# A change to a kernel

A Trainium2 kernel in raw Bass. Each change is traced through the code before it is run; then its result is given, and at the end why.

## The inputs

From the reference program:

~~~python
D_MODEL = 1024
BATCH = 1
SEQ = 256
DEPTH = 2
CTX_LEN = 256
GRID_W = 64
N_EVEN = (DEPTH + 1) // 2
N_ODD = DEPTH // 2
EPS = 1e-6
MLA_HEADS = 8
QK_NOPE = 64
QK_ROPE = 32
QK_HEAD = QK_NOPE + QK_ROPE
V_HEAD = 64
Q_LORA = 384
KV_LORA = 256
ROPE_BASE = 10000.0
Q_BLOCK = 128
FNET_GROUPS = 4
FNET_GROUP_W = 128
FNET_W = FNET_GROUPS * FNET_GROUP_W
CONF_GROUPS = 4
CONF_W = 512
CONF_WIDTH = 31
SC_W = 512
SC_WIDTH = 3
D_FF = -(-8 * D_MODEL // (3 * 256)) * 256
EVEN_KV_END = Q_LORA + KV_LORA + QK_ROPE
EVEN_IN = EVEN_KV_END + FNET_W
EVEN_MIX = MLA_HEADS * V_HEAD + FNET_W
ODD_IN = 2 * CONF_W + 3 * SC_W
ODD_MIX = CONF_W + SC_W
DEPTH_2 = 1
N_MIXERS = 2
N_MOD = 6
NORM_EPS = 1e-6
NA_HEADS = 16
NA_HEAD_DIM = D_MODEL // NA_HEADS
NA_WIN_H = 8
NA_WIN_W = 16
HY_FILTER_WIDTH = 64
HY_EMB_DIM = 33
HY_BANDS = (HY_EMB_DIM - 1) // 2
HY_SHORT_WIDTH = 3
HY_DECAY_TARGET = 1e-2
HY_SHORT_DECAY_PCT = 0.3
HY_LONG_DECAY_PCT = 1.5
D_FF_2 = 2816
FFN_CONV_WIDTH = 3
def setup_inputs(seed=0):
    out = dict(first_inputs(seed))
    for name, value in second_inputs(seed + 1).items():
        if name != "x":
            out[name + "_2"] = value
    return out
def setup_inputs(seed=0):
    import zlib
    import numpy as np
    out = dict(_drawn_inputs(seed))
    spreads = {}
    factors = {'ctx': 4.611,
     'a_q_ln_g': 8.0,
     'a_kv_ln_g': 8.0,
     'a_w_uq': 2.678,
     'a_w_uk': 2.957,
     'a_q_norm_g': 8.0,
     'a_k_norm_g': 8.0,
     'b_conf_dw_b': 8.0,
     'b_conf_ln_g': 7.388,
     'b_conf_ln_b': 8.0,
     'l0_norm1_2': 8.0,
     'l0_na_q_gain_2': 8.0,
     'l0_na_k_gain_2': 8.0,
     'l0_na_rpb_2': 8.0,
     'l0_ffn_conv_b_2': 31.669,
     'l0_norm2_2': 8.0}
    for name, (base, spread) in spreads.items():
        noise = np.random.default_rng([zlib.crc32(name.encode()), seed]).standard_normal(out[name].shape)
        drawn = base * np.exp(spread * noise) if base else spread * noise
        out[name] = jnp.asarray(drawn.astype(out[name].dtype))
    for name, factor in factors.items():
        out[name] = (out[name] * factor).astype(out[name].dtype)
    return out
~~~

## The kernel

This version passes the check below. Parts that the changes do not touch are left out, as marked.

~~~python
import math
from contextlib import ExitStack
import numpy as np
import concourse.bass as bass
from concourse import mybir
P = 128
D = 1024
KT = D // P
T = 256
F_FF = 2816
FT = F_FF // P
EPS = 1e-6
LAYERS = 3
MODS = 6 * KT
MLA_H, NOPE, ROPE_D, QK, VH = 8, 64, 32, 96, 64
QL_T, KVL_T, FN_T = 3, 2, 4
CONF_K, SC_K, CG = 31, 3, 4
NA_H, NA_D, GRID_W, WIN = 16, 64, 64, 16
ROWS = T // GRID_W
TOEP = 2 * GRID_W - 1
DRS = 2 * ROWS - 1
MASKED = -1e30
BLK = KT * P
RING = 6
AGRP = 4
# ... lines 26 to 30 left out
W_IN0, N_IN0 = 0, 10
W_UQ, N_UQ = 10, 3
W_UK, W_UV, W_OUT0 = 13, 14, 15
W_FF0 = W_OUT0 + KT
W_IN1, N_IN1 = W_FF0 + 3 * FT, 20
W_OUT1 = W_IN1 + N_IN1
W_FF1 = W_OUT1 + KT
# ... lines 38 to 42 left out
N_W = W_FF2 + 3 * FT
# ... lines 44 to 73 stand in the diff
ADA_ISSUED = ada_issue_table()
POOL_TAPS = [(g, k) for g in POOL_CONV for k in range(CONF_K)]
def added_to(m):
    return m - m // CONF_K
def columns(sizes):
    out, at = {}, 0
# ... lines 80 to 83 left out
PARAMS, N_PARAMS = columns([
    ("c", LAYERS * KT * 2), ("ada_b", LAYERS * MODS), ("norm1", LAYERS * KT), ("norm2", LAYERS * KT),
# ... lines 86 to 91 stand in the diff
STATS, N_STAT = columns(
    [(("norm", n), 2) for n in range(8)] + [("kv", 4), ("ql", 2), ("mq", 2 * MLA_H), ("mk", 4 * MLA_H), ("conf", 2 * CG)]
    + [(("qk", j), 8 if j < 8 else 4) for j in range(16)])
SQ_ORDER = (0, 1, 5, 2, 3, 4, 6, 7)
# ... lines 96 to 123 left out
    norm = 1.0 / math.sqrt(T * P)
# ... lines 125 to 128 left out
    first = np.clip(q - WIN // 2, 0, GRID_W - WIN)[:, None]
    put("mask", np.where((k >= first) & (k < first + WIN), 0.0, MASKED))
    return t
def program(nc, weights, ada, xt_in, ctx1_in, ctx2_in, params_in, consts_in, rpb_in, out_t):
    fp, fr = mybir.dt.float32, mybir.dt.float32r
    ALU, ACT, AX = mybir.AluOpType, mybir.ActivationFunctionType, mybir.AxisListType
    MUL, ADD, SUB = ALU.mult, ALU.add, ALU.subtract
    ctx = ExitStack()
    with ctx:
        def sb(name, shape, dt=fp):
            return ctx.enter_context(nc.sbuf_tensor(name, shape, dt))
        def sem(name):
            return ctx.enter_context(nc.semaphore(name))
# ... lines 142 to 149 left out
        con = sb("con", [P, N_CONSTS])
        cs = sb("cs", [P, LAYERS, KT, 2])
# ... lines 152 to 157 left out
        ada_s = sb("ada_s", [P, 4 * P])
# ... lines 159 to 161 left out
        sq = big[:, 2048:4096].rearrange("p (k t) -> p k t", k=KT)
        tmp = big[:, 4096:6144].rearrange("p (k t) -> p k t", k=KT)
# ... lines 164 to 177 left out
        bank = [ctx.enter_context(nc.psum_tensor(f"bank{i}", [P, 2 * T], fp)) for i in range(8)]
        def pc(name, j=0, n=1):
            c0, _ = PARAMS[name]
            return par[:, c0 + j:c0 + j + n]
        def cc(name, lo=0, hi=None):
            c0, c1 = CONSTS[name]
            return con[:, c0 + lo:(c1 if hi is None else c0 + hi)]
# ... lines 185 to 196 left out
        confp = vals[:, 0:2, :].rearrange("p a b -> p (a b)")[:, 0:CG * 288].rearrange("p (g t) -> p g t", g=CG)
        cacc = vals[:, 2, :].rearrange("p (g t) -> p g t", g=CG)
# ... lines 199 to 201 left out
        scp = big[:, 2048:2048 + CG * 264].rearrange("p (g t) -> p g t", g=CG)
        sacc = big[:, 4096:4096 + CG * T].rearrange("p (g t) -> p g t", g=CG)
        bias = sb("bias", [P, BIASES, GRID_W, DRS])
        cond_row = [bias[:].rearrange("p b c d -> p (b c d)")[:, 0:D], cc("dft_n")]
# ... lines 206 to 212 stand in the diff
        a_used = sem("ada_block_used")
        full = [sem(f"bank{i}_full") for i in range(8)]
        cs_ready, mod_ready, gain_ready = sem("cond_ready"), sem("mods_ready"), sem("gain_ready")
        const_ready, pads_ready = sem("const_ready"), sem("pads_ready")
        added, pool_taps = sem("squares_added"), sem("pool_taps")
        taps_made, rope_placed = sem("tap_products"), sem("rope_placed")
        sq_ready, root_ready, inv_ready = sem("norm_sq"), sem("root_ready"), sem("root_inverted")
        ada_copied, ada_turned, ada_cleared = sem("ada_copied"), sem("ada_turned"), sem("ada_cleared")
# ... lines 221 to 223 left out
        tmp_ready, hhi_ready, hlo_ready = sem("norm_scaled"), sem("h_hi_ready"), sem("h_lo_ready")
# ... lines 225 to 233 left out
        sg_ready, conf_ready, cen_ready, csq_ready = (
            sem("sigmoid_ready"), sem("conv_ready"), sem("centred"), sem("centred_sq"))
# ... lines 236 to 243 left out
        tiles, last_taken, made_count = {}, [None] * 8, [0] * 8
        def place_tile(name, b, taken, made=None):
            if made is None:
                made_count[b] += 1
                made = (full[b], made_count[b])
            tiles[name] = (b, made, last_taken[b])
            last_taken[b] = taken
        def used(w):
            return (w_used, w + 1)
        def place_stat(name, b):
            place_tile(("sum", name), b, (root_ready, STAT_ORDER.index(name) + 1))
        def place_norm(n):
# ... lines 256 to 262 stand in the diff
        for g in range(4):
            place_rows(g)
# ... lines 265 to 285 left out
        def place_attention(name, heads, at0, o0):
# ... lines 287 to 289 left out
            for p in range(heads // 2):
                place_tile((name, "o", p), 4 + p % 2, (o_normed, at0 // 4 + p + 1))
# ... lines 292 to 303 stand in the diff
                place_tile(("acc", layer, b), b, (x_updated, KT * (2 * layer + 1) + 2 * b + 2),
# ... lines 305 to 315 stand in the diff
                     else (sg_ready, g + 1) if j < 8 else (scc_ready, g - 3))
            place_tile(("in1", j), j % 4, taken, used(W_IN1 + j))
# ... lines 318 to 337 left out
        def write_tile(pe, name):
            b, _, before = tiles[name]
            if before:
                pe.wait_ge(*before)
            return bank[b]
        def wait_tile(eng, name):
            b, made, _ = tiles[name]
            eng.wait_ge(*made)
            return bank[b]
# ... lines 347 to 350 left out
        def wait_mods(eng, groups):
            eng.wait_ge(mod_ready, rows_before(groups))
            if sums_before(groups):
                eng.wait_ge(sum_mods, sums_before(groups))
        NORMS = [("x", T, 0, 0, 0), ("c", 0, 1, 0, 0), ("x", T, 0, 0, 1), ("x", T, 0, 1, 0),
                 ("x", T, 0, 1, 1), ("c", 0, 1, 2, 0), ("x", T, 0, 2, 0), ("x", T, 0, 2, 1)]
# ... lines 357 to 363 stand in the diff
        def _(sp):
            def load_w(w, s):
                if w >= RING:
                    sp.wait_ge(split_done, w - (RING - 1))
                sp.dma_start(w_raw[:, s, :], weights[w]).then_inc(w_loaded[s], 16)
            ada_next = [0]
            def ada_to(n):
                while ada_next[0] < n:
                    m = ada_next[0]
                    s, old = m % AGRP, STREAM[m // AGRP - 1] if m >= AGRP else -1
                    if old in ROW_GROUPS:
                        sp.wait_ge(a_used, AGRP * rows_before(old) + s + 1)
                    elif old >= 0:
                        sp.wait_ge(ada_summed, AGRP * sums_before(old) + s + 1)
# ... lines 378 to 388 stand in the diff
                tiles_of = slice(4 * half, 4 * half + 4)
                sp.wait_ge(x_updated, 5 * KT + 4 * half + 4)
                sp.dma_start(out_t[:, tiles_of, :], xT[:, tiles_of, :]).then_inc(stored, 16)
            sp.wait_ge(stored, 32)
        @block.gpsimd
        def _(pool):
            nc.gpsimd.memset(eps[:], EPS).then_inc(const_ready, 1)
            nc.gpsimd.memset(eps_q[:], QK * EPS).then_inc(const_ready, 1)
            def load_bias(h):
                if h >= BIASES:
                    pool.wait_ge(bias_used, h - (BIASES - 1))
                src = bass.AP(rpb_in.tensor, h * TOEP * DRS + (GRID_W - 1) * DRS,
# ... lines 401 to 426 left out
            for m, (g, k) in enumerate(POOL_TAPS):
# ... lines 428 to 432 left out
                nc.gpsimd.tensor_tensor(cacc[:, g, :], cacc[:, g, :], tap[:, m % TAP_RING, :], ADD)\
# ... lines 434 to 440 stand in the diff
            for h in range(BIASES):
# ... lines 442 to 449 left out
        def _(act):
# ... lines 451 to 457 left out
            def split_to(w):
                while hi_next[0] <= min(w, N_W - 1):
                    n = hi_next[0]
                    split_hi(n, n % RING, n // RING + 1)
                    hi_next[0] += 1
# ... lines 463 to 467 left out
            def root(name, width, bias=eps):
                b = wait_tile(act, ("sum", name))
                c0, c1 = STATS[name]
# ... lines 471 to 478 stand in the diff
                    nc.scalar.copy(cond_row[n][:, half * 512:(half + 1) * 512], b[:, :]).then_inc(cond_copied, 1)
            def square(n, k):
                src, upd = NORMS[n][0], UPDATES[n]
                if k == 0 and n < 2:
                    act.wait_ge((s_x, s_ctx)[n], 16)
                if k == 0 and n == 5:
                    act.wait_ge(s_ctx, 32)
                if src == "x" and upd:
                    act.wait_ge(x_updated, KT * (upd - 1) + k + 1)
                v = ctxT if src == "c" else xT
                nc.scalar.activation(sq_of(n)[:, k, :], v[:, k, :], ACT.Square).then_inc(sq_ready, 1)
            def norm_root(n):
                act.wait_ge(const_ready, 2)
                root(("norm", n), D)
            def shift(n, k):
                _, c0, col, layer, which = NORMS[n]
                act.wait_ge(tmp_ready, KT * n + k + 1)
                sh = mods[:, layer, 3 * KT * which + k, col:col + 1]
                nc.scalar.activation(h_hi[:, k, c0:c0 + T], tmp[:, k, :], ACT.Identity, bias=sh).then_inc(hhi_ready, 1)
            def norm(n):
                for k in range(KT):
                    shift(n, k)
            def project_out(w0, n):
                if n == 2:
                    for k in range(KT):
                        square(5, k)
                for j in range(KT):
# ... lines 506 to 511 stand in the diff
                square(n, KT - 1)
                norm_root(n)
# ... lines 514 to 551 left out
            def ffn(layer):
                w0, g0 = (W_FF0, W_FF1, W_FF2)[layer], FT * layer
                split_to(w0 + LEAD - 1)
                def turn(i, splits_on=True):
# ... lines 556 to 572 left out
                    def high(s):
                        act.wait_ge(ff_mul, 2 * i + (g0 + s + 3))
                        nc.scalar.copy(g_hi[:, s, :], gate_f[:, s, :]).then_inc(ff_hi, 1)
# ... lines 576 to 582 stand in the diff
                    if layer == 2:
# ... lines 584 to 598 left out
                hi_next[0] = w0 + 3 * FT + LEAD
            act.wait_ge(s_par, 16)
# ... lines 601 to 626 stand in the diff
            act.wait_ge(lat_ready, N_IN0 - 1)
            nc.scalar.activation(lsq[:, 0:1024], ckv.rearrange("p k t -> p (k t)"), ACT.Square).then_inc(lsq_ready, 1)
# ... lines 629 to 635 stand in the diff
            for k in range(KVL_T):
                act.wait_ge(ltmp_ready, k + 1)
                nc.scalar.copy(h_hi[:, 2 * k:2 * k + 2, T:2 * T],
                               tmp[:, 2 * k:2 * k + 2, :]).then_inc(lhi_ready, 1)
# ... lines 640 to 666 left out
            def tap_products(n):
                for m in range(made[0], made[0] + n):
                    g, k = POOL_TAPS[m]
                    src, wk = confp[:, g, 1 + k:1 + k + T], pc("conf_dw", CONF_K * g + k)
# ... lines 671 to 679 left out
# ... lines 680 to 686 stand in the diff
                    tap_products(min(5, CONF_K * (1 + (j > 6)) - made[0]))
                if j < 8 and j % 2 == 0:
                    b = wait_tile(act, ("in1", j))
                    if j >= 4:
                        act.wait_ge(conf_ready, j // 2 - 1)
# ... lines 692 to 741 left out
        def _(dve):
            lo_next = [0]
            seq = [0]
            def step(ins):
                seq[0] += 1
                ins.then_inc(dve_seq, 1)
                dve.wait_ge(dve_seq, seq[0])
# ... lines 749 to 752 left out
            def split_to(w):
                while lo_next[0] <= min(w, N_W - 1):
                    n = lo_next[0]
                    split_lo(n, n % RING)
                    lo_next[0] += 1
            def ada_take(g):
                dve.wait_ge(ada_turned, rows_before(g) + 1)
# ... lines 760 to 766 stand in the diff
            def add_mod_biases(n):
                while bias_next[0] < n:
                    g = SUM_GROUPS[bias_next[0]]
                    dve.wait_ge(ada_summed, AGRP * sums_before(g) + AGRP)
                    of_group = flat_mods[:, AGRP * g:AGRP * (g + 1), 0]
                    nc.vector.tensor_tensor(of_group, of_group, pc("ada_b", AGRP * g, AGRP), ADD).then_inc(sum_mods, 1)
                    bias_next[0] += 1
            def sum_mod_blocks(n):
# ... lines 775 to 786 left out
            def invert(name):
                c0, c1 = STATS[name]
                dve.wait_ge(root_ready, STAT_ORDER.index(name) + 1)
                nc.vector.reciprocal(stat[:, c0:c1], stat[:, c0:c1]).then_inc(inv_ready, 1)
            def norm_gain(n):
                src, c0, col, layer, which = NORMS[n]
                m0 = 3 * KT * which
# ... lines 794 to 799 stand in the diff
                if n not in (0, 1, 5):
                    invert(("norm", n))
                wait_mods(dve, MOD_GROUPS[n])
                step(nc.vector.scalar_tensor_tensor(
                    out=gain[:], in0=mods[:, layer, m0 + KT:m0 + 2 * KT, col], scalar=1.0,
                    in1=pc("norm2" if which else "norm1", KT * layer, KT), op0=ADD, op1=MUL))
            def scale(n, k):
                v = ctxT if NORMS[n][0] == "c" else xT
                inv = wait_tile(dve, ("inv", n))
                nc.vector.scalar_tensor_tensor(out=tmp[:, k, :], in0=v[:, k, :], scalar=gain[:, k:k + 1],
                                               in1=inv[:, 0:T], op0=MUL, op1=MUL).then_inc(tmp_ready, 1)
            def shift_low(n, k):
                src, c0, col, layer, which = NORMS[n]
                m0 = 3 * KT * which
                dve.wait_ge(hhi_ready, KT * n + k + 1)
                nc.vector.scalar_tensor_tensor(
                    out=h_lo[:, k, c0:c0 + T], in0=tmp[:, k, :], scalar=mods[:, layer, m0 + k, col:col + 1],
                    in1=h_hi[:, k, c0:c0 + T].bitcast(fp), op0=ADD, op1=SUB).then_inc(hlo_ready, 1)
            def norm(n):
                norm_gain(n)
                scale(n, 0)
                scale(n, 1)
                for k in range(KT):
                    if k + 2 < KT:
                        scale(n, k + 2)
                    shift_low(n, k)
            def attention(name, heads, at0, o0, w_next):
                def maximum(n):
                    b = wait_tile(dve, (name, "sc", n))
                    if name == "na":
# ... lines 830 to 833 left out
                        ins = nc.vector.tensor_tensor(
# ... lines 835 to 877 left out
            def project_out(layer, w0):
                wait_mods(dve, 12 * layer + 6)
                for j in range(KT):
# ... lines 881 to 884 left out
                    nc.vector.scalar_tensor_tensor(out=xT[:, j, :], in0=b[:, 0:T],
# ... lines 886 to 892 stand in the diff
                def turn(i, splits_on=True):
# ... lines 894 to 896 left out
                    def convolve(s):
                        at = PARAMS["ff_conv"][0]
# ... lines 899 to 909 left out
                    def product(s):
                        b = tiles[("up", layer, s)][0]
                        half = T if layer < 2 else 0
                        if layer == 2:
                            dve.wait_ge(w_used, 6 * i + (w0 + 2 * s + 2))
# ... lines 915 to 917 left out
                    def low(s):
# ... lines 919 to 929 stand in the diff
                    lo(4)
                    lo(5)
                    if sums:
                        sum_mod_blocks(1)
# ... lines 934 to 945 left out
                    if sums > 3:
# ... lines 947 to 952 stand in the diff
                    lo(9, splits_on)
                    if sums > 2:
# ... lines 955 to 967 left out
                for j in range(KT):
                    b, made, _ = tiles["acc", layer, j // 2]
# ... lines 970 to 973 left out
                    nc.vector.scalar_tensor_tensor(out=xT[:, j, :], in0=bank[b][:, (j % 2) * T:(j % 2 + 1) * T],
# ... lines 975 to 991 stand in the diff
                r1, r2 = rot1[NOPE:QK, 0:n], rot2[NOPE:QK, 0:n]
                yield nc.vector.scalar_tensor_tensor(out=shape(r2), in0=shape(b), scalar=gains, in1=table("sin", QK),
                                                     op0=MUL, op1=MUL)
                step(nc.vector.tensor_tensor(shape(r1), shape(dst), table("cos", NOPE), MUL))
# ... lines 996 to 1007 stand in the diff
                    dve.wait_ge(kr_taken, 1)
# ... lines 1009 to 1015 stand in the diff
                    out=tmp[:, 2 * k:2 * k + 2, :].rearrange("p a t -> p (a t)"), in0=ckv[:, k, :],
                    scalar=pc("kv_ln", k), in1=inv[:, :], op0=MUL, op1=MUL).then_inc(ltmp_ready, 1)
# ... lines 1018 to 1029 left out
            for g in range(FN_T):
                b = wait_tile(dve, ("dft2", g))
# ... lines 1032 to 1039 stand in the diff
                q = querT[:, 2 * u:2 * u + 2, :].rearrange("p a t -> p (a t)")
                step(nc.vector.tensor_scalar(q[0:QK, :], b[0:QK, :], pc("q_norm")[0:QK, :], None, MUL))
                ops = rotate(q[NOPE:QK, :], b[QK:P, :], pc("q_norm")[QK:P, :], 2 * T)
# ... lines 1043 to 1049 stand in the diff
                for e in range(2):
                    rows = slice(e * NOPE, (e + 1) * NOPE)
# ... lines 1052 to 1060 stand in the diff
                dve.wait_ge(rope_placed, h + 1)
                nc.vector.tensor_tensor(keysT[0:QK, h, :], keysT[0:QK, h, :], inv[0:QK, :], MUL).then_inc(head_ready, 1)
# ... lines 1063 to 1069 left out
            def conv_taps(n):
# ... lines 1071 to 1089 stand in the diff
                if j < 8 and j % 2:
# ... lines 1091 to 1095 left out
                elif 8 <= j < 16 and j % 2:
# ... lines 1097 to 1102 left out
                    for k in range(SC_K):
                        src = scp[:, g, k:k + T]
                        wk = pc("sc_dw", SC_K * g + k)
# ... lines 1106 to 1110 left out
                elif j >= 16:
                    g = j - 16
                    b = wait_tile(dve, ("in1", j))
                    nc.vector.tensor_tensor(sacc[:, g, :], b[:, 0:T], sacc[:, g, :], MUL).then_inc(sc_out, 1)
                    if g:
                        short_low(g - 1)
# ... lines 1117 to 1123 stand in the diff
                if j == 16:
# ... lines 1125 to 1174 left out
        def _(pe):
# ... lines 1176 to 1179 left out
            def wtile(w, c0, n):
                return w_hi[:, w % RING, c0:c0 + n], w_lo[:, w % RING, c0:c0 + n]
# ... lines 1182 to 1204 stand in the diff
                b = write_tile(pe, ("sum", name))
# ... lines 1206 to 1222 left out
                b = write_tile(pe, ("sum", ("norm", n)))
# ... lines 1224 to 1235 left out
            def norm_spread(n):
                pe.wait_ge(inv_ready, STAT_ORDER.index(("norm", n)) + 1)
                c0 = STATS["norm", n][0]
                spread(("inv", n), [column(c0), column(c0 + 1)])
            def norm(n, rows=None):
                if rows:
                    ada_rows(rows, range(3))
                norm_sums(n)
                if rows:
                    ada_rows(rows, range(3, 5))
                norm_spread(n)
                if rows:
                    ada_rows(rows, range(5, KT))
            def project(name, w, rhs, n, after_norm=None):
                b = write_tile(pe, name)
                split_ready(w)
                for k in range(KT):
                    if after_norm is not None:
                        pe.wait_ge(hlo_ready, KT * after_norm + k + 1)
                    a = wtile(w, k * P, P)
                    ins = split3(b[:, 0:n], a[0], a[1], rhs(h_hi, k), rhs(h_lo, k), k == 0, k == KT - 1)
                ins.then_inc(w_used, 1)
            def project_four(names, w, rhs, order, ready):
                banks = [write_tile(pe, name) for name in names]
                split_ready(w + len(names) - 1)
                for k in order:
                    pe.wait_ge(*ready(k))
                    for j, b in enumerate(banks):
                        a = wtile(w + j, k * P, P)
                        ins = split3(b[:, 0:T], a[0], a[1], rhs(h_hi, k), rhs(h_lo, k), k == order[0], k == order[-1])
                        if k == order[-1]:
                            ins.then_inc(w_used, 1)
# ... lines 1268 to 1316 left out
            def project_out(layer, w0):
# ... lines 1318 to 1320 left out
                project_four([("out", layer, j) for j in range(4)], w0, mixed, order, mixed_ready)
# ... lines 1322 to 1327 stand in the diff
                def turn(i):
# ... lines 1329 to 1351 left out
                            write_tile(pe, ("acc", layer, j // 2))
                        b = bank[tiles[("acc", layer, j // 2)][0]]
# ... lines 1354 to 1359 left out
                    for s in range(2):
# ... lines 1361 to 1364 left out
                                ins.then_inc(acc_done, 1)
# ... lines 1366 to 1372 stand in the diff
                with pe.Fori(2, FT // 2 - 1) as i:
# ... lines 1374 to 1397 stand in the diff
                 ones)
            pe.wait_ge(lsq_ready, 2)
# ... lines 1400 to 1412 stand in the diff
            c0 = STATS["ql"][0]
# ... lines 1414 to 1450 left out
                    b = write_tile(pe, ("sum", "mq")) if u == 0 else bank[tiles["sum", "mq"][0]]
# ... lines 1452 to 1458 left out
                        pe.wait_ge(full_of(("sum", "mq")), tiles["sum", "mq"][1][1])
                        pe.sem_inc(w_used, N_UQ)
                else:
                    b = bank[tiles["sum", "mk"][0]]
                    if u == 4:
                        write_tile(pe, ("sum", "mk"))
# ... lines 1465 to 1484 left out
            for t in range(4):
                b = write_tile(pe, ("v0", t))
                for k in range(KVL_T):
                    at = (2 * k + t // 2, T + (t % 2) * P)
# ... lines 1489 to 1497 left out
            pe.wait_ge(head_ready, MLA_H)
# ... lines 1499 to 1511 stand in the diff
                    cond_spread(1)
                if j == 15:
                    pe.wait_ge(conf_ready, 9)
# ... lines 1515 to 1519 left out
                                         start=True, stop=True).then_inc(full_of(("csum", half)), 1)
# ... lines 1521 to 1526 stand in the diff
                spread(("inv", "conf", half), [column(c0 + 4 * half + t) for t in range(4)])
# ... lines 1528 to 1576 left out
    def across(at, m, tiles=None):
# ... lines 1578 to 1601 left out
    across(W_IN1, np.concatenate([woven(gate, a), woven(scc, sx), sb_], axis=1))
# ... lines 1603 to 1615 left out
    rows = m.transpose(0, 4, 1, 3, 2, 5).reshape(N_A // AGRP, AGRP, P, BLK)
    sums = m.reshape(LAYERS, D, MODS // AGRP, AGRP, P).transpose(0, 2, 3, 4, 1).reshape(N_A // AGRP, AGRP, P, BLK)
    rows[SUM_GROUPS] = sums[SUM_GROUPS]
# ... lines 1619 to 1652 left out
    rows = rpb[:, WIN // 2 - ROWS:WIN // 2 - 1 + ROWS, :]
# ... lines 1654 to 1671 left out
~~~

## The check

Each version is built for the chip and then run in the instruction-level simulator with its race detector on. The run must end, and the outputs must be finite and agree with the reference within bounds. A version can fail by a data race, a semaphore race, a deadlock, NaN or inf, wrong values, a read of memory that it has not written, or a refusal by the build. The simulator fills memory that was never written with NaN and refuses most reads of bytes that still belong to an earlier tile.

## Change 1, to the kernel above

~~~diff
--- before.py
+++ after.py
@@ -44,30 +44,28 @@
 N_A = LAYERS * MODS
 ROW_GROUPS = [0, 1, 2, 3, 24, 25, 26, 27]
 SUM_GROUPS = [g for g in range(N_A // AGRP) if g not in ROW_GROUPS]
-STREAM = [0, 1, 2, 3, 4, 24, *range(5, 12), 25, *range(12, 22), 26, 27, 22, 23, *range(28, N_A // AGRP)]
+STREAM = [0, 1, 2, 3, *range(4, 12), 24, *range(12, 22), 25, 26, 27, 22, 23, *range(28, N_A // AGRP)]
 assert N_A % AGRP == 0 and FT % 2 == 0
 def rows_before(g):
     return sum(n < g for n in ROW_GROUPS)
 def sums_before(g):
     return sum(n < g for n in SUM_GROUPS)
-def ff0_sums(i):
-    return 4 if i < 10 else 0
-def ff1_sums(i):
-    return 3 if i < 8 else 0
+FF0_SUMS = [0, 5, 5, 5, 5, 4, 4, 4, 4, 4, 0]
+FF1_SUMS = [0] + 8 * [3] + 2 * [0]
 def ada_issue_table():
-    at = {w: 17 + w - RING for w in range(RING, 10)}
+    at = {RING + n: 17 + n for n in range(4)}
     at.update({14 + n: 21 + n for n in range(4)})
-    at.update({21: 40, 22: 42, 23: 43, 24: 44, 25: 48, 27: 50, 28: 51, 29: 52, 30: 53, 31: 54, 32: 55, 33: 56, 35: 60})
-    for i in range(FT // 2):
-        w, m = W_FF0 + 13 + 6 * i, 56 + sum(ff0_sums(n) for n in range(i))
-        for late, n in ((0, 6), (1, 7), (3, 8)):
-            at[w + late] = min(100, m + n)
-    at[W_IN1 + 12] = 104
+    at.update({18: 26, 19: 28, 21: 37, 22: 38, 23: 39, 24: 40, 25: 44, 27: 48, 28: 49, 29: 50, 30: 51, 31: 52, 35: 56})
+    for w0, sums, first, cap in ((W_FF0, FF0_SUMS, 52, 96), (W_FF1, FF1_SUMS, 104, 132)):
+        for i, n in enumerate(sums):
+            m = first + AGRP + sum(sums[:i])
+            if n:
+                at[w0 + 13 + 6 * i] = min(cap, m + 2)
+                at[w0 + 14 + 6 * i] = min(cap, m + n - 1)
+                at[w0 + 16 + 6 * i] = min(cap, m + n)
+    at[W_IN1 + 12] = 100
+    at[W_OUT1 + 11] = 104
     at[W_FF1 + 12] = 108
-    for i in range(FT // 2):
-        w, m = W_FF1 + 13 + 6 * i, 104 + sum(ff1_sums(n) for n in range(i))
-        for late, n in ((0, 6), (3, 7)):
-            at[w + late] = min(132, m + n)
     for j in range(16):
         at[W_K2 + 4 + RING + j] = min(N_A, 132 + j)
     return at
@@ -86,6 +84,7 @@
     ("q_ln", QL_T), ("kv_ln", KVL_T), ("q_norm", 1), ("k_norm", 1), ("k_nope", 1),
     ("conf_dw", CG * CONF_K), ("conf_b", CG), ("ln_g", CG), ("ln_b", CG), ("sc_dw", CG * SC_K),
     ("na_q", 1), ("na_k", 1), ("ff_conv", FT * 4)])
+N_SELECT = 142
 CONSTS, N_CONSTS = columns([
     ("ident", P), ("ones", 1), ("of_pair", 2), ("of_rope", MLA_H), ("of_query", 1), ("of_cond", 2), ("cos", T),
     ("sin", T), ("dft_c", 2 * P), ("dft_n", 2 * 2 * T), ("mask", GRID_W)])
@@ -206,7 +205,8 @@
         nsq = work[:, 0:1024].rearrange("p (b t) -> p b t", b=2)
         gpad = vals[:, 0, 0:2 * (T + 2)].rearrange("p (b t) -> p b t", b=2)
         taps = sb("taps", [P, 2, 4])
-        s_par, s_con, s_x, s_ctx = sem("params_loaded"), sem("consts_loaded"), sem("x_loaded"), sem("ctx_loaded")
+        s_par, s_con, s_x, s_ctx = sem("params_loaded"), sem("selectors_loaded"), sem("x_loaded"), sem("ctx_loaded")
+        s_tab = sem("tables_loaded")
         w_loaded = [sem(f"w_loaded{i}") for i in range(RING)]
         a_loaded = [sem(f"a_loaded{i}") for i in range(AGRP)]
         hi_done, split_done, w_used = sem("w_hi_done"), sem("w_split_done"), sem("w_used")
@@ -256,7 +256,9 @@
             place_stat(("norm", n), 7)
             place_tile(("inv", n), 4 if n == 1 else 5, (tmp_ready, KT * (n + 1)))
         def place_rows(g):
-            place_tile(("rows", g), 6, (mod_ready, rows_before(g) + 1), (a_used, AGRP * rows_before(g) + AGRP))
+            n = rows_before(g)
+            place_tile(("rows", g), 0 if n in (1, 3) else 6, (ada_copied, n + 1), (a_used, AGRP * (n + 1)))
+            place_tile(("columns", g), (1, 4)[n % 2] if n < 4 else 6, (mod_ready, n + 1), (ada_turned, n + 1))
         def place_cond(n, b0):
             for half in range(2):
                 place_tile(("cond", n, half), b0 + half, (cond_copied, 2 * n + half + 1))
@@ -292,12 +294,15 @@
         def place_ffn(layer):
             if layer == 0:
                 place_stat(("norm", 5), 6)
+            if layer == 1:
+                last_taken[6] = (conf_ready, 9)
+                place_rows(26)
             for j in range(KT):
                 place_tile(("out", layer, j), j % 4, (x_updated, 2 * KT * layer + j + 1),
                            used((W_OUT0, W_OUT1, W_OUT2)[layer] + j))
             place_norm((2, 4, 7)[layer])
             if layer < 2:
-                place_rows((25, 27)[layer])
+                place_rows((24, 27)[layer])
             if layer == 1:
                 place_tile(("inv", 5), 6, (tmp_ready, KT * 6))
             for b in range(4):
@@ -305,11 +310,10 @@
                            used((W_FF0, W_FF1, W_FF2)[layer] + 3 * FT - 1))
             for s in range(2):
                 place_tile(("up", layer, s), 4 + s, (ff_mul, FT * (layer + 1) + s + 1), used(-1))
-        place_rows(24)
         place_attention("mla", MLA_H, 0, 4)
         place_ffn(0)
         place_norm(3)
-        place_rows(26)
+        place_rows(25)
         for j in range(N_IN1):
             g = j // 2
             taken = ((sc_out, j - 15) if j >= 16 else (conf_ready, g + 1) if j % 2
@@ -357,7 +361,7 @@
         UPDATES = [0, 0, 1, 2, 3, 4, 4, 5]
         POOLED = [7, 7, 7, 4, 7, 7, 4, 7]
         def sq_of(n):
-            return tmp if n in (1, 5) else sq
+            return tmp if n == 5 else sq
         MOD_GROUPS = [4, 4, 10, 16, 22, 28, 28, 34]
         block = ctx.enter_context(nc.Block())
         @block.sync
@@ -378,11 +382,17 @@
                     sp.dma_start(a_raw[:, s, :], ada[AGRP * STREAM[m // AGRP] + s]).then_inc(a_loaded[s], 16)
                     ada_next[0] += 1
             sp.dma_start(par[:], params_in).then_inc(s_par, 16)
+            sp.dma_start(con[:, 0:N_SELECT], consts_in[:, 0:N_SELECT]).then_inc(s_con, 16)
             ada_to(AGRP)
             sp.dma_start(xT[:], xt_in).then_inc(s_x, 16)
+            ada_to(2 * AGRP)
+            load_w(0, 0)
+            ada_to(3 * AGRP)
+            load_w(1, 1)
+            ada_to(4 * AGRP)
             sp.dma_start(ctxT, ctx1_in).then_inc(s_ctx, 16)
-            sp.dma_start(con[:], consts_in).then_inc(s_con, 16)
-            for w in range(N_W):
+            sp.dma_start(con[:, N_SELECT:N_CONSTS], consts_in[:, N_SELECT:N_CONSTS]).then_inc(s_tab, 16)
+            for w in range(2, N_W):
                 ada_to(ADA_ISSUED.get(w, 0))
                 load_w(w, w % RING)
             for half in range(2):
@@ -434,7 +444,7 @@
                     .then_inc(pool_taps, 1)
             add_squares(4)
             add_squares(6)
-            pool.wait_ge(s_con, 16)
+            pool.wait_ge(s_tab, 16)
             pool.wait_ge(ada_summed, AGRP * sums_before(24))
             for h in range(BIASES):
                 load_bias(h)
@@ -471,8 +481,10 @@
                 nc.scalar.activation(stat[:, c0:c1], b[:, 0:c1 - c0], ACT.Sqrt, bias=bias[:], scale=1.0 / width)\
                     .then_inc(root_ready, 1)
             def ada_copy(g):
-                act.wait_ge(a_used, AGRP * rows_before(g) + AGRP)
-                nc.scalar.copy(ada_s[:], bank[6][:, :]).then_inc(ada_copied, 1)
+                b = wait_tile(act, ("rows", g))
+                if rows_before(g):
+                    act.wait_ge(ada_turned, rows_before(g))
+                nc.scalar.copy(ada_s[:], b[:, :]).then_inc(ada_copied, 1)
             def cond_copy(n):
                 for half in range(2):
                     b = wait_tile(act, ("cond", n, half))
@@ -506,6 +518,8 @@
                     split_to(w0 + max(j + LEAD, 5))
                     if j == 5 and n == 2:
                         norm_root(5)
+                    if j == 5 and n == 4:
+                        ada_copy(26)
                     if j:
                         square(n, j - 1)
                 warm(ACT.Sqrt)
@@ -576,7 +590,7 @@
                     hi(4)
                     hi(5)
                     if layer < 2 and i == 0:
-                        ada_copy((25, 27)[layer])
+                        ada_copy((24, 27)[layer])
                     if layer == 1 and i >= 3:
                         shift(5, i - 3)
                     activate(0)
@@ -601,26 +615,32 @@
             nc.scalar.activation(cs[:].rearrange("p l k c -> p (l k c)"), pc("c", 0, LAYERS * KT * 2), ACT.Silu)\
                 .then_inc(cs_ready, 1)
             ada_copy(0)
-            for n in range(2):
-                for k in range(KT):
-                    square(n, k)
-            for g in range(1, 4):
-                ada_copy(g)
-                if g < 3:
-                    norm_root(g - 1)
+            for k in range(KT):
+                square(0, k)
             cond_copy(0)
-            split_to(0)
+            ada_copy(1)
+            norm_root(0)
+            ada_copy(2)
+            split_to(1)
+            ada_copy(3)
             norm(0)
-            split_to(4)
-            norm(1)
+            split_to(3)
             for j in range(N_IN0):
                 split_to(W_IN0 + j + LEAD)
+                if j == 0:
+                    for k in range(KT):
+                        square(1, k)
+                if j == 2:
+                    norm_root(1)
                 b = wait_tile(act, ("in0", j))
                 if j == 9:
                     nc.scalar.activation(kr_sq, b[:, :], ACT.Square).then_inc(krsq_ready, 1)
                 else:
                     dst, n = ((cq[:, j, :], T) if j < 3 else (fu[:, j - 3, :], T) if j < 7 else (ckv[:, j - 7, :], 2 * T))
                     nc.scalar.copy(dst, b[:, 0:n]).then_inc(lat_ready, 1)
+                if 2 <= j < 6:
+                    shift(1, 2 * j - 4)
+                    shift(1, 2 * j - 3)
             split_to(W_UV)
             lsq = sq[:, :, :].rearrange("p k t -> p (k t)")
             warm(ACT.Sqrt)
@@ -629,7 +649,6 @@
             nc.scalar.activation(lsq[:, 1024:1792], cq.rearrange("p k t -> p (k t)"), ACT.Square).then_inc(lsq_ready, 1)
             root("kv", KVL_T * P)
             root("ql", QL_T * P)
-            ada_copy(24)
             for g in range(FN_T):
                 b = wait_tile(act, ("dft1", g))
                 nc.scalar.copy(f1[:, g, :, :].rearrange("p u c -> p (u c)"), b[:, :]).then_inc(f1_ready, 1)
@@ -680,7 +699,7 @@
             for j in range(N_IN1):
                 split_to(W_IN1 + max(j + LEAD, 5))
                 if j == 1:
-                    ada_copy(26)
+                    ada_copy(25)
                 if j == 4:
                     cond_copy(1)
                 if j >= 2:
@@ -760,7 +779,8 @@
                 at = PARAMS["ada_b"][0]
                 mflat = mods[:].rearrange("p l m c -> p (l m) c")
                 dst, b = mflat[:, AGRP * g:AGRP * (g + 1), :], par[:, at + AGRP * g:at + AGRP * (g + 1)]
-                nc.vector.tensor_tensor(dst, bank[6][:, 0:2 * AGRP].rearrange("p (m c) -> p m c", c=2),
+                bank_of = bank[tiles["columns", g][0]]
+                nc.vector.tensor_tensor(dst, bank_of[:, 0:2 * AGRP].rearrange("p (m c) -> p m c", c=2),
                                         b.unsqueeze(2).broadcast_to([P, AGRP, 2]), ADD).then_inc(mod_ready, 1)
             sums_next, bias_next = [0], [0]
             flat_mods = mods[:].rearrange("p l m c -> p (l m) c")
@@ -794,6 +814,7 @@
                 if n == 0:
                     dve.wait_ge(s_x, 16)
                 if n == 1:
+                    invert(("norm", 1))
                     dve.wait_ge(s_ctx, 16)
                 if n == 5:
                     dve.wait_ge(s_ctx, 32)
@@ -886,7 +907,9 @@
                                                    scalar=mods[:, layer, 2 * KT + j, 0:1], in1=xT[:, j, :],
                                                    op0=MUL, op1=ADD).then_inc(x_updated, 1)
                     if layer == 0:
-                        sum_mod_blocks(1)
+                        sum_mod_blocks((2, 2, 1, 1, 1, 1, 0, 0)[j])
+                    if layer == 1 and j == 6:
+                        ada_take(26)
             def ffn(layer):
                 w0, g0 = (W_FF0, W_FF1, W_FF2)[layer], FT * layer
                 split_to(w0 + LEAD - 1)
@@ -919,11 +942,9 @@
                         dve.wait_ge(ff_hi, 2 * i + (g0 + s + 1))
                         nc.vector.tensor_tensor(g_lo[:, s, :], gate_f[:, s, :], g_hi[:, s, :].bitcast(fp), SUB)\
                             .then_inc(ff_lo, 1)
-                    sums = (ff0_sums(i), ff1_sums(i), 0)[layer] if layer < 2 else 0
-                    if layer == 0 and i == 1:
-                        ada_take(25)
-                    if layer == 1 and i == 1:
-                        ada_take(27)
+                    sums = (FF0_SUMS, FF1_SUMS)[layer][i] if layer < 2 else 0
+                    if layer < 2 and i == 1:
+                        ada_take((24, 27)[layer])
                     if layer == 1 and i == 3:
                         add_mod_biases(sums_before(24))
                         norm_gain(5)
@@ -947,6 +968,8 @@
                         sum_mod_blocks(1)
                     product(1)
                     low(1)
+                    if sums > 4:
+                        sum_mod_blocks(1)
                     if layer == 1 and i >= 3:
                         shift_low(5, i - 3)
                     lo(8, splits_on)
@@ -975,17 +998,18 @@
                                                    scalar=mods[:, layer, 5 * KT + j, 0:1], in1=xT[:, j, :],
                                                    op0=MUL, op1=ADD).then_inc(x_updated, 1)
             nc.vector.memset(bank[6][:, :], 0.0).then_inc(ada_cleared, 1)
+            nc.vector.memset(bank[0][:, :], 0.0).then_inc(ada_cleared, 1)
             dve.sem_inc(ff_mul, 2)
             dve.wait_ge(s_par, 16)
             ada_take(0)
-            for g in range(1, 4):
-                ada_take(g)
-                if g < 3:
-                    invert(("norm", g - 1))
+            ada_take(1)
+            invert(("norm", 0))
             split_to(0)
+            ada_take(2)
+            split_to(1)
+            ada_take(3)
             norm(0)
-            split_to(4)
-            norm(1)
+            split_to(3)
             def rotate(dst, b, gains, n):
                 shape = lambda a: a.rearrange("p (e t) -> p e t", t=T)
                 table = lambda name, lo: cc(name)[lo:lo + ROPE_D, :].unsqueeze(1).broadcast_to([ROPE_D, n // T, T])
@@ -996,12 +1020,18 @@
                 yield nc.vector.tensor_tensor(dst, r1, r2, ADD)
             for j in range(N_IN0):
                 split_to(W_IN0 + j + LEAD)
-                if 3 <= j < 7:
-                    sum_mod_blocks(1)
+                if j == 2:
+                    norm_gain(1)
+                if 2 <= j < 6:
+                    for k in (2 * j - 4, 2 * j - 3):
+                        scale(1, k)
+                    for k in (2 * j - 4, 2 * j - 3):
+                        shift_low(1, k)
+                sum_mod_blocks((0, 0, 0, 1, 1, 1, 1, 2, 2, 0)[j])
                 if j == 9:
                     b = wait_tile(dve, ("in0", j))
                     dve.wait_ge(krsq_ready, 1)
-                    dve.wait_ge(s_con, 16)
+                    dve.wait_ge(s_tab, 16)
                     step(nc.vector.tensor_scalar(rope_k[NOPE:QK, :], b[NOPE:QK, :], pc("k_norm")[NOPE:QK, :], None, MUL))
                     ops = rotate(rope_k[NOPE:QK, T:2 * T], b[QK:P, T:2 * T], pc("k_norm")[QK:P, :], T)
                     next(ops).then_inc(kr_taken, 1)
@@ -1009,7 +1039,9 @@
                     next(ops).then_inc(rope_ready, 1)
             split_to(W_UV)
             invert("kv")
+            sum_mod_blocks(1)
             invert("ql")
+            sum_mod_blocks(4)
             inv = wait_tile(dve, ("inv", "kv"))
             for k in range(KVL_T):
                 nc.vector.scalar_tensor_tensor(
@@ -1032,8 +1064,6 @@
                 dve.wait_ge(o_hi, g + 1)
                 nc.vector.tensor_tensor(h_lo[:, 4 + g, 0:T], b[:, 0:T], h_hi[:, 4 + g, 0:T].bitcast(fp), SUB)\
                     .then_inc(o_lo, 1)
-            ada_take(24)
-            sum_mod_blocks(4)
             for u in range(4):
                 b = wait_tile(dve, ("pj", u))
                 dve.wait_ge(usq_ready, u + 1)
@@ -1043,7 +1073,6 @@
                 next(ops).then_inc(unit_ready, 1)
                 dve.wait_ge(unit_ready, u + 1)
                 step(next(ops))
-                sum_mod_blocks(1)
             for u in range(4, 8):
                 b = wait_tile(dve, ("pj", u))
                 dve.wait_ge(usq_ready, u + 1)
@@ -1052,9 +1081,9 @@
                     ins = nc.vector.tensor_scalar(keysT[0:NOPE, 2 * (u - 4) + e, :], b[rows, :], pc("k_nope")[rows, :],
                                                   None, MUL)
                 ins.then_inc(unit_ready, 1)
-                sum_mod_blocks(1)
             invert("mq")
             invert("mk")
+            sum_mod_blocks(3)
             dve.wait_ge(unit_ready, 8)
             for h in range(MLA_H):
                 inv = wait_tile(dve, ("inv", "mk", h))
@@ -1071,19 +1100,20 @@
                 for g, k in tap_list[taps_done[0]:taps_done[0] + n]:
                     src = confp[:, g, 1 + k:1 + k + T]
                     wk = pc("conf_dw", CONF_K * g + k)
+                    acc = bank[6][:, (g // 2) * T:(g // 2 + 1) * T]
                     if k == 0:
-                        ins = nc.vector.tensor_scalar(cacc[:, g, :], src, wk, pc("conf_b", g), MUL, ADD)
+                        ins = nc.vector.tensor_scalar(acc, src, wk, pc("conf_b", g), MUL, ADD)
                     else:
-                        ins = nc.vector.scalar_tensor_tensor(out=cacc[:, g, :], in0=src, scalar=wk,
-                                                             in1=cacc[:, g, :], op0=MUL, op1=ADD)
+                        ins = nc.vector.scalar_tensor_tensor(out=acc if k < CONF_K - 1 else cacc[:, g, :], in0=src,
+                                                             scalar=wk, in1=acc, op0=MUL, op1=ADD)
                     step(ins)
                 taps_done[0] = min(len(tap_list), taps_done[0] + n)
             def short_low(g):
                 dve.wait_ge(o_hi, 8 + g + 1)
                 nc.vector.tensor_tensor(h_lo[:, 4 + g, 0:T], sacc[:, g, :], h_hi[:, 4 + g, 0:T].bitcast(fp), SUB)\
                     .then_inc(o_lo, 1)
-            step(nc.vector.memset(confp, 0.0))
-            step(nc.vector.memset(scp, 0.0))
+            for pad in (confp[:, :, 0:16], confp[:, :, 16 + T:], scp[:, :, 0:1], scp[:, :, 1 + T:]):
+                step(nc.vector.memset(pad, 0.0))
             for j in range(N_IN1):
                 split_to(W_IN1 + max(j + LEAD, 5))
                 g = j // 2
@@ -1117,7 +1147,7 @@
                 if 2 <= j:
                     conv_taps(min(5, CONF_K * (min(CG, (j + 1) // 2) // 2) - taps_done[0]))
                 if j == 1:
-                    ada_take(26)
+                    ada_take(25)
                 if j == 15:
                     conv_taps(len(tap_list) - taps_done[0])
                     dve.sem_inc(conf_ready, 1)
@@ -1182,23 +1212,25 @@
             def split_ready(w):
                 pe.wait_ge(split_done, w + 1)
             def ada_rows(g, ks=range(KT)):
+                b = bank[tiles["rows", g][0]]
                 if ks[0] == 0:
-                    if g == 0:
-                        pe.wait_ge(ada_cleared, 1)
+                    if g < 2:
+                        pe.wait_ge(ada_cleared, g + 1)
                     write_tile(pe, ("rows", g))
                 for k in ks:
                     s, part = k // 2, k % 4
                     if k % 2 == 0:
                         pe.wait_ge(a_loaded[s], 16 * STREAM.index(g) + 16)
-                    ins = nc.tensor.matmul(bank[6][32 * part:32 * part + 2, :], cs[:, g // (MODS // AGRP), k, :],
+                    ins = nc.tensor.matmul(b[32 * part:32 * part + 2, :], cs[:, g // (MODS // AGRP), k, :],
                                            a_raw[:, s, (k % 2) * 512:(k % 2 + 1) * 512], start=(k < 4), stop=(k >= 4),
                                            tile_position=(0, 32 * part))
                     if k % 2:
                         ins.then_inc(a_used, 1)
             def ada_columns(g):
+                b = write_tile(pe, ("columns", g))
                 pe.wait_ge(ada_copied, rows_before(g) + 1)
                 for m in range(AGRP):
-                    ins = nc.tensor.matmul(bank[6][:, 2 * m:2 * m + 2], ada_s[:, m * P:(m + 1) * P], cc("of_cond"),
+                    ins = nc.tensor.matmul(b[:, 2 * m:2 * m + 2], ada_s[:, m * P:(m + 1) * P], cc("of_cond"),
                                            start=True, stop=True)
                 ins.then_inc(ada_turned, 1)
             def sums(name, tiles_of, select):
@@ -1322,6 +1354,8 @@
                 for j in range(4, KT):
                     if layer == 0 and j == 5:
                         norm_sums(5)
+                    if layer == 1 and j == 6:
+                        ada_columns(26)
                     project(("out", layer, j), w0 + j, mixed, T)
             def ffn(layer):
                 w0, g0 = (W_FF0, W_FF1, W_FF2)[layer], FT * layer
@@ -1366,7 +1400,7 @@
                         ins.then_inc(w_used, 1)
                 turn(0)
                 if layer < 2:
-                    ada_columns((25, 27)[layer])
+                    ada_columns((24, 27)[layer])
                 turn(1)
                 if layer == 1:
                     norm_spread(5)
@@ -1374,24 +1408,29 @@
                     turn(i)
                 turn(FT // 2 - 1)
             pe.wait_ge(cs_ready, 1)
-            for g in range(4):
-                ada_rows(g)
-                if g == 0:
-                    pe.wait_ge(s_con, 16)
-                ada_columns(g)
-                if 0 < g < 3:
-                    norm_sums(g - 1)
+            ada_rows(0)
+            pe.wait_ge(s_con, 16)
             cond_spread(0)
+            ada_rows(1)
+            ada_columns(0)
+            norm_sums(0)
+            ada_rows(2)
+            ada_columns(1)
             norm_spread(0)
-            norm_spread(1)
-            for j in range(N_IN0):
+            ada_rows(3)
+            ada_columns(2)
+            ada_columns(3)
+            project_four([("in0", j) for j in range(2)], W_IN0, xs, range(KT), lambda k: (hlo_ready, k + 1))
+            norm_sums(1)
+            for j in range(2, N_IN0):
                 if j == 7:
                     pe.wait_ge(hlo_ready, 2 * KT)
                 if j < 7:
-                    project(("in0", j), W_IN0 + j, xs, T, after_norm=0 if j == 0 else None)
+                    project(("in0", j), W_IN0 + j, xs, T)
                 else:
                     project(("in0", j), W_IN0 + j, both, 2 * T)
-            ada_rows(24)
+                if j == 2:
+                    norm_spread(1)
             lsq = sq[:, :, :].rearrange("p k t -> p (k t)")
             pe.wait_ge(lsq_ready, 1)
             sums("kv", [[lsq[:, k * 512 + t * P:k * 512 + (t + 1) * P] for k in range(KVL_T)] for t in range(4)],
@@ -1400,13 +1439,13 @@
             sums("ql", [[lsq[:, 1024 + k * T + t * P:1024 + k * T + (t + 1) * P] for k in range(QL_T)]
                         for t in range(2)], ones)
             pe.wait_ge(lat_ready, N_IN0 - 1)
+            pe.wait_ge(s_tab, 16)
             for g in range(FN_T):
                 b = write_tile(pe, ("dft1", g))
                 for t in range(2):
                     ins = nc.tensor.matmul(b[:, t * T:(t + 1) * T], fu[:, g, t * P:(t + 1) * P], cc("dft_c"),
                                            start=True, stop=True)
                 ins.then_inc(full_of(("dft1", g)), 1)
-            ada_columns(24)
             pe.wait_ge(inv_ready, STAT_ORDER.index("ql") + 1)
             c0 = STATS["kv"][0]
             spread(("inv", "kv"), [column(c0 + t) for t in range(4)])
@@ -1499,13 +1538,13 @@
             attention("mla", MLA_H, 0, lambda h: (querT[0:QK, h, :], keysT[0:QK, h, :]),
                       lambda h, kt: vals0[:, kt, h * VH:(h + 1) * VH])
             project_out(0, W_OUT0)
-            norm(2, 25)
+            norm(2, 24)
             ffn(0)
-            norm(3, 26)
+            norm(3, 25)
             project_four([("in1", j) for j in range(4)], W_IN1, xs, range(KT), lambda k: (hlo_ready, 3 * KT + k + 1))
             for j in range(3, N_IN1):
                 if j == 3:
-                    ada_columns(26)
+                    ada_columns(25)
                 if j > 3:
                     project(("in1", j), W_IN1 + j, xs, T)
                 if j == 4:
@@ -1521,6 +1560,7 @@
                 if j == 17:
                     pe.wait_ge(csq_ready, 2)
                     sums("conf", [[csq[:, g, t * P:(t + 1) * P]] for g in range(CG) for t in range(2)], ones)
+            ada_rows(26)
             pe.wait_ge(inv_ready, STAT_ORDER.index("conf") + 1)
             c0 = STATS["conf"][0]
             for half in range(2):
~~~

### Trace

1. Hunks in order.
- STREAM moves groups 24, 25 and 26. FF0_SUMS and FF1_SUMS replace two functions, and the issue table is rewritten.
- N_SELECT=142 splits the constants load; `s_tab` is new.
- place_rows uses banks 0/6 for rows and 1/4/6 for columns.
- Groups 24, 25 and 26 take new places in ACT, DVE and PE. `last_taken[6] = (conf_ready, 9)` is set by hand.
- sq_of(1) becomes sq.
- SP reorders its first loads.
- ACT, DVE and PE prologues interleave norm 1 with in0.
- sum_mod_blocks calls are redistributed, with a fifth call in an FFN turn.
- conv_taps accumulates in bank 6. Pads are cleared instead of whole buffers.
- ada_rows(26) goes after in1, and ada_columns/ada_take(26) into project_out(1).

2. Constants. ident 128, ones 1, of_pair 2, of_rope 8, of_query 1, of_cond 2 add to 142, so `con[:, 0:N_SELECT]` ends before cos. `cc("of_cond")` is behind PE's s_con wait. The cos/sin reads follow `dve.wait_ge(s_tab, 16)`, dft_c follows `pe.wait_ge(s_tab, 16)`, and Pool waits for s_tab. Each new half has a waiting reader.

3. Prologue banks. Rows 0..3 lie in banks 6, 0, 6, 0; columns 0..3 in 1, 4, 1, 4. Rows 2 waits for ada_copied 1, rows 3 for ada_copied 2, columns 2 for mod_ready 1 and columns 3 for mod_ready 2. Columns contract all 128 partitions of ada_s, so the unwritten rows of bank 0 must be finite: `memset(bank[0]...)` and `pe.wait_ge(ada_cleared, g + 1)` give that for g=1. ada_s is overwritten only after `act.wait_ge(ada_turned, rows_before(g))`. The rows flags start k=0..3 in four different quadrants and accumulate k=4..7; the Trainium skill's PSUM page clears bits per bank and quadrant, so the groups do not disturb each other. The bank given to place_cond is left out.

4. Does square(1,k) overwrite sq while PE still sums norm 0? ACT issues it after norm(0), whose shifts wait for tmp_ready. That needs inv 0, the root, and thus the finished sums. No overlap there. tmp for norm 1 is written by DVE after its own hhi_ready waits of norm 0. The addresses of ctxT, cq, fu and ckv are left out, so whether a latent copy touches ctxT or tmp during j=2..5 cannot be settled.

5. Bank 6 in the convolution. DVE takes columns 25 at j==1, before taps begin at j>=2. ACT read rows 25 before PE turned them. Rows 26 waits for conf_ready 9, which DVE raises after the last tap. VectorE may read and write fp32 PSUM, with one PSUM tensor input here (`in1=acc`), and `step` waits between taps. The placements of other tiles in those banks are partly left out.

6. Stream positions. Groups 4..11 hold m=16..47, 24 m=48..51, groups 12..21 m=52..91, 25 m=92..95, 26 m=96..99, 27 m=100..103, 22 and 23 m=104..111, and 28 onward from m=112. Sum block c is m=c+16 for c<32, c+20 for c<72, c+32 after.

7. SP in layer 0. W_FF0=23. Table: 35→56, 42→58, 43→60, 45→61, 48→63. Load 42 needs m=57 issued, so m=53 summed, which is in turn 1; weight 42 is split in turn 2. Turn 2 takes m=57..61; m=61 is issued before load 48, after load 47 waits for split_done 42, that is splits through 41. The turns split six weights each (LEAD is left out; the printed lo(4)..lo(9) fit 4), so turn 2 reaches 44 by its last sum. Last turn with sums, i=9: base 88, entries 94, 95, 96; sums 88..91 free the slots of group 25. No cycle in these.

8. Group 26: m=96..99 at w=101, after group 25 is used in norm(3). Group 27: m=100..103 at w=120, after PE's ada_rows(26), which precedes project_out(1). The order works.

9. Layer 1 sums. W_FF1=117. Table entry 129→108 issues m=104..107, after load 128 has waited for split_done 123. The ffn's DVE starts with `split_to(w0 + LEAD - 1)`, about 120, so no block from m=104 can be summed before turn 0. Hence at most c=72 are summed on entering ffn(1). The later totals agree: 28 sum groups are 112 blocks, FF1 takes 24, and 16 are left for the layer 2 projections from `W_K2` on (132+j), so 72.

10. Who waits for those sums? DVE at `if layer == 1 and i == 3:` calls `add_mod_biases(sums_before(24))` before `norm_gain(5)`. sums_before(24)=20. The last group of that loop is g=23: `dve.wait_ge(ada_summed, AGRP * sums_before(g) + AGRP)` = 4*19+4 = 80. So eight of FF1's blocks, m=104..111, must be summed before turn 3 reaches this line.
- Before the change ff1_sums gave 3 in turns 0, 1, 2: 72+9=81, enough.
- Now `FF1_SUMS = [0] + 8 * [3] + 2 * [0]`: turn 0 gives 0, turn 1 gives 3, turn 2 gives 3, so 78.

11. Can the missing two arrive otherwise? Blocks 78 and 79 are summed in turn 3. The call stands directly after `sums = ...[layer][i]` and the ada_take, while the turn's first `if sums: sum_mod_blocks(1)` comes after lo(4) and lo(5). DVE is one in-order queue, so it stops at the wait and never reaches its own sums. The body of sum_mod_blocks is left out, but its calls stand in DVE's program and SP's waits treat ada_summed as one increment per block. The hidden calls in a turn are tied to `sums`: for 3 they must make three, as the totals in step 9 demand. Nothing printed raises ada_summed from another engine.

12. Does the halt spread? PE waits in norm_spread(5) after turn 1 for inverse 5, which was made earlier; its later turns need DVE's splits and products. ACT's shift(5, 0) at i=3 needs tmp_ready from scale(5, ...), which follows norm_gain(5). SP waits for splits. x_updated of layer 1 never arrives and the output is never stored.

13. Weighing. The printed prologue, stream reorder and bank changes hold; residual doubts are unseen aliases of ctxT/tmp and unseen bank placements. The certain fault is the count: DVE waits for 80 summed blocks in turn 3 of ffn(1) with 78 in its program before it. The forecast is a hang on every schedule.

Verdict before the run: it deadlocks (chance of passing: 5 in 100).

### Result

The version deadlocked.

~~~text
DeadlockException: Deadlock detected!
simulate(): machine quiescent with 9 timeline(s) still parked — deadlock:
  Core 0: DVE waits for an instruction of its own.
  The program has branches, so an instruction said to be still to come may never run.
  Core 0: DVE is stuck at I-4782 (TensorTensor, kernel.py:792): ada_block_summed (Sem143) is 78 and must be >= 80. DVE I-4793 (TensorScalarPtr, kernel.py:801) would add 1, but comes 6 instructions after this wait, on the same engine; 33 more instructions would add to it.
  Core 0: ACT is stuck at I-2415 (Activation, kernel.py:509): norm_scaled (Sem148) is 40 and must be >= 41. DVE I-4795 (TensorScalarPtr, kernel.py:830) would add 1, but comes 7 instructions after I-4782, where DVE is stuck; 23 more instructions would add to it.
  Core 0: SP is stuck at I-566 (DMACopy, kernel.py:372): w_split_done (Sem116) is 139 and must be >= 140. DVE I-4789 (TensorTensor, kernel.py:770) would add 1, but comes 4 instructions after I-4782, where DVE is stuck; 87 more instructions would add to it.
  Core 0: PL is stuck at I-1188 (TensorTensor, kernel.py:418): norm_sq (Sem136) is 48 and must be >= 50. ACT I-2636 (Activation, kernel.py:501) would add 1, but comes 135 instructions after I-2415, where ACT is stuck; 15 more instructions would add to it.
  Core 0: PE is stuck at 
~~~

## Trying a fix

Steps 9 to 11 already found this fault. In turn 3 of ffn(1), `add_mod_biases` asks ada_block_summed for 80, 4*19+4. The 78 is 72+3+3, and I-4793, the next sum, stands behind I-4782 on DVE. The repair must supply two more sums in turns 1 and 2.

~~~diff
--- before.py
+++ after.py
@@ -52,5 +52,5 @@
     return sum(n < g for n in SUM_GROUPS)
 FF0_SUMS = [0, 5, 5, 5, 5, 4, 4, 4, 4, 4, 0]
-FF1_SUMS = [0] + 8 * [3] + 2 * [0]
+FF1_SUMS = [0] + 3 * [4] + 4 * [3] + 3 * [0]
 def ada_issue_table():
     at = {RING + n: 17 + n for n in range(4)}
~~~

Turns 1 and 2 now sum eight blocks, 72+8 = 80, and the eleven entries still total 24. The table follows the list: loads 139 and 145 carry 112 and 116, so each turn finds its four blocks issued. The fourth call, `if sums > 3`, already serves layer 0. Its scratch use beside norm 5 is the new risk; a second fault after turn 3, which the hang hid, is the larger one. Chance of passing: 85 in 100.

The patched version passed the check.

The run confirms that 80 sums now stand before the wait, and no second fault showed; the patched version was not run on a chip. That a turn with `sums` of 4 makes four calls, and that their scratch is free beside norm 5, rested partly on left-out lines; the pass bears it out for the simulator only. It cures the fault and keeps the empty turn 0. It gives up the even three per turn: turns 1 to 3 take four, turn 8 none. "must supply two more sums in turns 1 and 2" is too strong: turn 0 precedes the wait too, and gave three before the change.

## Why change 1 failed

The deciding rule is that an in-order engine cannot pass a wait whose missing increments stand behind it in its own stream. It comes from the message and the code. Before the change `ff1_sums` gave three sums in turn 0 as well, which brought the same call to 81. The Trainium skill's PSUM page makes VectorE's queue strict FIFO, so a chip would hang too (not run).

The trace in hindsight. Steps 10 and 11 decided it, and they hold.

Step 1 is false in that `STREAM` moves group 26: it stands at index 24, m=96, before and after, and of the row groups only 24 and 25 move. Step 12 is false in "x_updated of layer 1 never arrives": `project_out(1)` has already given its eight, counts 17 to 24; only the eight of `ffn(1)` are missing. Its ACT claim holds: shift(5, 0) needs 41 and finds 40.

The 72 of step 9 leaned on left-out bodies and an unseen LEAD; the reported count confirms it, with the six from turns 1 and 2. That inverse 5 "was made earlier" rested on unseen lines. The patched version settles the doubts on aliases of ctxT and tmp and on bank placement, for the simulator only.

To carry over. When per-turn work counts are rescheduled, recount the cumulative total at every wait inside the loop, and compare it with the increments that stand before that wait on the same in-order engine. Check also whether the waiting reader needs those results at all: here `norm_gain(5)` and the shifts of norm 5 read layer 2's first 16 columns, groups 24 to 27, which are all row groups, while the wait asks for sum groups up to 23.
